# A change to a kernel

A Trainium2 kernel in raw Bass. Each change is traced through the code before it is run; then its result is given, and at the end why.

## The inputs

From the reference program:

~~~python
D_MODEL = 1024
BATCH = 1
SEQ = 128
DEPTH = 2
DEC_BATCH = 1
DEC_SEQ = 1024
PAST_LEN = 128
GRID_W = 64
HEAD_DIM = 64
ROPE_PAIRS = HEAD_DIM // 4
ROPE_THETA = 10000.0
Q_BLOCK = 128
EPS = 1e-6
DA_HEADS = 4
DA_VDIM = 2 * HEAD_DIM
DA_QK_W = DA_HEADS * 2 * HEAD_DIM
DA_W = DA_HEADS * DA_VDIM
ML_HEADS = 4
ML_DIM = 128
ML_W = ML_HEADS * ML_DIM
ML_CHUNK = 128
N_GATES = 2 * 2 * ML_HEADS
EVEN_WIDTHS = (DA_QK_W, DA_QK_W, DA_W, ML_W, ML_W, ML_W, ML_W, N_GATES)
EVEN_IN = 2 * DA_QK_W + DA_W + 4 * ML_W + N_GATES
MIX_W = DA_W + ML_W
GQA_Q_HEADS = 16
GQA_KV_HEADS = 4
GQA_GROUP = GQA_Q_HEADS // GQA_KV_HEADS
ODD_WIDTHS = (GQA_Q_HEADS * HEAD_DIM, GQA_KV_HEADS * HEAD_DIM, GQA_KV_HEADS * HEAD_DIM)
ODD_IN = (GQA_Q_HEADS + 2 * GQA_KV_HEADS) * HEAD_DIM
D_FF = -(-8 * D_MODEL // (3 * 256)) * 256
N_EVEN = (DEPTH + 1) // 2
N_ODD = DEPTH // 2
F32 = jnp.float32
kernel_name = 'hybrid_flow_diffattn_mlstm_gqa_step'
~~~

The reference program's inputs, by name, type and shape:

~~~text
x_prompt: float32 [1, 128, 1024]
x_sample: float32 [1, 1024, 1024]
c: float32 [1, 1024]
cache_da_k: float32 [1, 1, 128, 4, 2, 64]
cache_da_v: float32 [1, 1, 128, 4, 128]
state_mlstm_C: float32 [1, 1, 2, 4, 128, 128]
state_mlstm_n: float32 [1, 1, 2, 4, 128]
state_mlstm_m: float32 [1, 1, 2, 4]
cache_gqa_k: float32 [1, 1, 128, 4, 64]
cache_gqa_v: float32 [1, 1, 128, 4, 64]
c_ctx: float32 [1024]
norm1: float32 [2, 1024]
norm2: float32 [2, 1024]
w_mod: float32 [2, 1024, 6144]
b_mod: float32 [2, 6144]
w_in_even: float32 [1, 1024, 3600]
b_gate_even: float32 [1, 2, 2, 4]
qk_gain_even: float32 [1, 2, 2, 64]
lam_even: float32 [1, 4, 64]
da_norm_even: float32 [1, 128]
ml_norm_even: float32 [1, 128]
w_out_even: float32 [1, 1024, 1024]
w_in_odd: float32 [1, 1024, 1536]
qk_gain_odd: float32 [1, 2, 64]
w_out_odd: float32 [1, 1024, 1024]
w_ffn_in: float32 [2, 1024, 5632]
w_ffn_out: float32 [2, 2816, 1024]
~~~

## The kernel

This version passes the check below. Parts that the changes do not touch are left out, as marked.

~~~python
from contextlib import ExitStack
import numpy as np
import concourse.bass as bass
from concourse import mybir
F32 = mybir.dt.float32
F32R = mybir.dt.float32r
ACT = mybir.ActivationFunctionType
ALU = mybir.AluOpType
AX = mybir.AxisListType
P = 128
D = 1024
KB = D // P
NT = 9
NL = NT - 1
TOK = NT * P
HD = 64
# ... lines 17 to 20 left out
MOD_CHUNKS = N_MOD // 512
EPS = 1e-6
# ... lines 23 to 39 left out
class Link:
    def __init__(self, eng, sem, base=0):
        self.eng, self.sem, self.base, self.n = eng, sem, base, 0
    def __call__(self, ins):
        ins.then_inc(self.sem, 1)
        self.n += 1
        self.eng.wait_ge(self.sem, self.base + self.n)
class Program:
# ... lines 48 to 52 left out
    def sem(self, name):
        if self.cleared:
            handle = self.cleared.pop()
        else:
            handle = self.stack.enter_context(self.nc.semaphore(name + f"_{len(self.sems)}"))
            self.sems.append(handle)
        self.counting.append(handle)
        return handle
# ... lines 61 to 81 left out
    def sb(self, stack, name, shape, dt=F32):
        self.n_buf += 1
        return stack.enter_context(self.nc.sbuf_tensor(f"{name}_{self.n_buf}", shape, dt))
    def ps(self, stack, name, shape):
        self.n_buf += 1
        return stack.enter_context(self.nc.psum_tensor(f"{name}_{self.n_buf}", shape, F32))
    def par(self, name):
        a, b = PAR[name]
        return self.params[:, a:b]
    def load_parameters(self):
        nc = self.nc
        loaded, own, silu = self.sem("par_loaded"), self.sem("par_vector"), self.sem("par_scalar")
# ... lines 94 to 126 left out
        HALVES = 2 * MOD_CHUNKS * 2
        loaded = [self.sem(f"mod_loaded{i}") for i in range(4)]
        w_hi_done, w_lo_done, product, row_read, turned, own, split, acc_read = (
            self.sem("mod_" + x) for x in ("w_hi", "w_lo", "product", "row_read", "turned", "vector", "cond_split", "acc_read"))
# ... lines 131 to 149 left out
                    def body(layer, c, parity, again):
                        for h in range(2):
                            n = (layer * MOD_CHUNKS + c) * 2 + h
                            slot = 2 * parity + h
                            if again:
                                sync.wait_ge(w_lo_done, n - 3)
                            sync.dma_start(raw[:, slot], w_mod[layer, c, h]).then_inc(loaded[slot], 16)
# ... lines 157 to 159 left out
                    def body(layer, c, parity, again):
                        chunk = layer * MOD_CHUNKS + c
                        for h in range(2):
                            slot = 2 * parity + h
                            act.wait_ge(loaded[slot], (c - parity) * 8 + (layer * (MOD_CHUNKS // 2) + 1) * 16)
                            if again:
                                act.wait_ge(product, chunk - 1)
                            nc.scalar.activation(hi[:, slot], raw[:, slot], ACT.Copy).then_inc(w_hi_done, 1)
# ... lines 168 to 174 left out
                    def body(layer, c, parity, again):
                        chunk = layer * MOD_CHUNKS + c
                        for h in range(2):
                            slot = 2 * parity + h
                            dve.wait_ge(w_hi_done, chunk * 2 + h + 1)
                            nc.vector.tensor_tensor(lo[:, slot], raw[:, slot], hi[:, slot].bitcast(F32), ALU.subtract).then_inc(w_lo_done, 1)
                        dve.wait_ge(product, chunk + 1)
                        if again:
                            dve.wait_ge(turned, chunk - 1)
                        nc.vector.tensor_copy(row[:, parity], rbank[:, parity]).then_inc(row_read, 1)
# ... lines 185 to 235 left out
    def norm(self, layer, which):
        nc = self.nc
        scale, shift = self.norm_scale[layer][which], self.mod[layer][:, 24 * which:24 * which + 8, :]
        gate = self.mod[layer][:, 24 * which + 16:24 * which + 24, :]
        first = layer == 0 and which == 0
# ... lines 241 to 244 left out
        stored = self.sem("x_stored")
        squared, rms, normed, turned = (self.sem(f"norm_{x}") for x in ("squared", "rms", "normed", "turned"))
        scaled, split, rpow, gate_turned, gate_read = (self.sem(f"norm_{x}") for x in ("scaled", "split", "pow", "gate_turned", "gate_read"))
        x = self.x
        NB, NH = 4, 3
        with ExitStack() as s:
# ... lines 251 to 255 left out
            with nc.Block() as block:
# ... lines 257 to 265 left out
                def _(act):
# ... lines 267 to 270 left out
                    for n, (t0, cnt, k) in enumerate(items):
# ... lines 272 to 275 left out
                        nc.scalar.activation(h[:, n % NH, 0:cnt * P], bank[:, n % NB, 0:cnt * P], ACT.Identity,
                                             scale=scale[:, k, c:c + 1], bias=shift[:, k, c:c + 1]).then_inc(scaled, 1)
# ... lines 278 to 306 left out
    def gate_rows(self, layer, which, out):
# ... lines 308 to 310 left out
        with ExitStack() as s:
            bank = self.ps(s, "gate_bank", [P, 4, 512])
            with nc.Block() as block:
                @block.tensor
                def _(pe):
                    for n in range(4):
                        for j in range(4):
                            k = 4 * (n % 2) + j
                            mm = nc.tensor.transpose(bank[:, n, j * P:(j + 1) * P],
                                                     gate[:, k, n // 2:n // 2 + 1].to_broadcast([P, P]), self.ident)
                        mm.then_inc(turned, 1)
                @block.scalar
                def _(act):
# ... lines 324 to 336 stand in the diff
        gate_loaded, gate_split, gate_out = self.sem("wg_loaded"), self.sem("wg_split"), self.sem("gates_out")
        def over_chunks(eng, body):
            body(0, 0, False)
            if chunks > 1:
# ... lines 341 to 345 left out
            if chunks > 2 and chunks % 2:
                body(chunks - 1, 0, True)
        with ExitStack() as s:
            raw = self.sb(s, "w_raw", [P, RAW, 4 * 512])
# ... lines 350 to 355 stand in the diff
                wg_lo = self.sb(s, "wg_lo", [P, KB * N_GATES], F32R)
            bank = self.ps(s, "tile_sum", [P, 3, 512])
            gbank = self.ps(s, "gates_sum", [P, 512]) if gates else None
            with nc.Block() as block:
                @block.sync
                def _(sync):
# ... lines 362 to 367 left out
                    if residual is not None:
                        src = self.t["x"] if residual["first"] else self.t["x_kept"]
                        sync.dma_start(self.x[:], src).then_inc(x_back, 16)
                    def body(c, parity, again):
                        last = isinstance(c, int) and c == chunks - 1
                        if not last:
                            for h in range(2):
                                sync.wait_ge(lo_done, c * 2 + (h + 3 - RAW))
# ... lines 376 to 406 stand in the diff
                    def tile(acc, t, rhs, wait):
                        for k in range(KB):
                            if wait is not None and k % 4 == 0:
# ... lines 410 to 416 left out
                    def body(c, parity, again):
# ... lines 418 to 424 stand in the diff
                                pe.wait_ge(tile_read, c * NT + (t - 2))
                            mm = tile(bank[:, t % 3], t, rhs,
                                      (lambda h: pe.wait_ge(lo_done, c * 2 + h + 1)) if t == 0 else None)
                            mm.then_inc(tile_done, 1)
                    over_chunks(pe, body)
                    if gates:
# ... lines 431 to 435 left out
                        mm.then_inc(tile_done, 1)
                @block.vector
                def _(dve):
                    if gates:
                        dve.wait_ge(gate_split, 1)
# ... lines 441 to 456 stand in the diff
                                if not fresh or t >= OB:
                                    dve.wait_ge(gated, c * NT + t - OB + 1)
                                nc.vector.tensor_tensor(ob[:, slot], bank[:, t % 3],
                                                        residual["gate"][:, 0 if t == 0 else 1, cols], ALU.mult).then_inc(tile_read, 1)
                                dve.wait_ge(tile_read, c * NT + t + 1)
                                nc.vector.tensor_tensor(self.x[:, t, cols], self.x[:, t, cols], ob[:, slot],
                                                        ALU.add).then_inc(gated, 1)
# ... lines 464 to 469 left out
    def feed_forward(self, layer, gate_rows):
# ... lines 471 to 484 left out
        with ExitStack() as s:
# ... lines 486 to 496 left out
            with nc.Block() as block:
# ... lines 498 to 503 left out
                    def body(g, first, last):
                        for j, (u, nxt) in enumerate(TURN[:2] if last else TURN):
                            sync.wait_ge(lo_done, g * UNITS + (4 + j - RAW + 1))
                            sync.dma_start(raw[:, (4 + j) % RAW], w[layer, g + nxt, u]).then_inc(loaded[(4 + j) % RAW], 16)
# ... lines 508 to 548 left out
                    def body(g, first, last):
                        for j, (u, nxt) in enumerate(TURN[:2] if last else TURN):
                            make(g * UNITS + 4 + j + 1, (4 + j) % RAW, u)
                        for m in range(18):
                            if not first:
                                pool.wait_ge(added, g * 18 + m - 17)
                            add(g, m)
                    over_groups(pool, body)
                @block.tensor
                def _(pe):
# ... lines 559 to 575 left out
                    def body(g, first, last):
# ... lines 577 to 586 left out
                        for m in range(18):
                            t, half = m // 2, m % 2
# ... lines 589 to 600 left out
                def _(dve):
                    def body(g, first, last):
# ... lines 603 to 614 left out
                        for m in range(18):
                            t, half = m // 2, m % 2
# ... lines 617 to 622 left out
    def attention(self, diff, src):
        nc = self.nc
        QH = 8 if diff else 16
        KH = 8 if diff else 4
        VH, VW = (4, 128) if diff else (4, 64)
        QW, KW, VF = QH * HD, KH * HD, VH * VW
        KVW = KW + VF
        NKB = NT + 1
        HEADS = 4 if diff else 16
# ... lines 632 to 639 stand in the diff
        s = ExitStack()
# ... lines 641 to 742 stand in the diff
                    low = KS[HD:P, :, NT, :]
                    nc.vector.tensor_tensor(low, ck[HD:P, :].rearrange("p (h k) -> p h k", h=KH), low.bitcast(F32),
                                            ALU.subtract).then_inc(k_lo, 1)
# ... lines 746 to 782 stand in the diff
            pmix = self.sb(s2, "probs_mixed", [P, 9 * P]) if diff else None
# ... lines 784 to 798 left out
            qbank = self.ps(s2, "q_bank", [P, 2, P])
            HALVES = QW // 512
# ... lines 801 to 803 left out
            def before(t, first):
                return {k: 0 if first else first_n[k] + (t - 1) * latent_n[k] for k in first_n}
            def over_tiles(eng, body):
                body(0, True, False)
                with eng.Fori(1, NT - 1) as t:
                    body(t, False, False)
                body(NT - 1, False, True)
            with nc.Block() as block:
                @block.sync
# ... lines 813 to 842 stand in the diff
                        b = before(t, first)
                        ch, w = (1, P) if first else (3, CW)
                        blocks = 1 if first else 3
                        def turn_pair(j):
# ... lines 847 to 853 stand in the diff
                            key_map = m if diff else m // 4
# ... lines 855 to 892 left out
                        def values(h):
                            pe.wait_ge(p_done if diff else e_done, b["head"] + h + 1 if diff else b["s"] + ch * (h + 1))
                            if diff and not first and h == 0:
                                pe.wait_ge(on_lo, t)
                            turn_probs(h, 0)
                            for c in range(ch):
# ... lines 899 to 905 stand in the diff
                            if h > 0:
                                values(h - 1)
                            if diff:
                                scores(h * NM + 1)
                            j = h + 1 if diff else h // 2 + 1
# ... lines 911 to 920 left out
                def _(act):
                    def body(t, first, last):
                        b = before(t, first)
                        ch, w = (1, P) if first else (3, CW)
                        def pair(j):
# ... lines 926 to 929 left out
                        def exps(m):
# ... lines 931 to 937 left out
                            for c in range(ch):
                                n = m * ch + c
                                acc = dict(accum_out=sums[:, m % 2, c:c + 1]) if diff else {}
                                nc.scalar.activation(pbuf[:, m % 2, c * w:(c + 1) * w], sbank[:, n % 4, 0:w], ACT.Exp,
                                                     bias=nb[:, m % 2:m % 2 + 1], scale=HD ** -0.5, **acc).then_inc(e_done, 1)
                        def probs_hi(h):
                            for c in range(ch):
                                n = h * ch + c
                                act.wait_ge(pt_turned, b["tr"] + n + 1)
# ... lines 947 to 957 stand in the diff
# ... lines 958 to 960 left out
                            j = h + 1 if diff else h // 2 + 1
                            if (diff or h % 2 == 0) and j < PAIRS:
                                pair(j)
                        probs_hi(HEADS - 1)
                        if diff:
                            act.wait_ge(on_turned, t + 1)
                            nc.scalar.activation(self.hi[:, 0:4, bass.ds(t * P, P)], tbank[:, 0].rearrange("p (a b) -> p a b", a=4),
                                                 ACT.Copy).then_inc(on_hi, 1)
                    over_tiles(act, body)
                @block.vector
                def _(dve):
                    def per_tile(first):
# ... lines 973 to 986 stand in the diff
                            nc.vector.tensor_tensor(qT_lo[:, j % 2], qbank[:], qT_hi[:, j % 2].bitcast(F32), ALU.subtract).then_inc(q_lo, 1)
# ... lines 988 to 1015 left out
                        def finish(h):
# ... lines 1017 to 1021 left out
                            else:
                                mine = slice(HD * (h % 2), HD * (h % 2) + HD)
                                cols = bass.ds(t * P, P)
                                link(nc.vector.reciprocal(rT[:], obank[HD:P, 0:P]))
                                nc.vector.tensor_tensor(oT[mine], obank[0:HD, 0:P], rT[:], ALU.mult).then_inc(o_read, 1)
                                dve.wait_ge(o_read, b["head"] + h + 1)
# ... lines 1028 to 1036 stand in the diff
                                if h > 0:
# ... lines 1038 to 1047 left out
                                    finish(h - 1)
# ... lines 1049 to 1057 stand in the diff
                            probs_lo(HEADS - 1, c)
                        finish(HEADS - 1)
                        if diff:
# ... lines 1061 to 1065 left out
                            nc.vector.tensor_tensor(on[:], on[:], st[:, 2, :, None].broadcast_to([P, 4, P]), ALU.mult).then_inc(o_normed, 1)
                            dve.wait_ge(o_normed, 2 * t + 1)
                            nc.vector.tensor_tensor(on[:], on[:], self.da_gain[:, None, :].broadcast_to([P, 4, P]), ALU.mult).then_inc(o_normed, 1)
                            dve.wait_ge(on_hi, t + 1)
# ... lines 1070 to 1076 stand in the diff
        nc = self.nc
        R = 36
        padded, turned, own, act_own, cols_turned, cols_read, stored, row_zero = (
            self.sem("mg_" + x) for x in ("padded", "turned", "vector", "scalar", "cols_turned", "cols_read", "stored", "row_zero"))
        NQ = 6
        with ExitStack() as s:
# ... lines 1083 to 1094 left out
            with nc.Block() as block:
                @block.vector
                def _(dve):
# ... lines 1098 to 1100 left out
                    for d in range(2):
                        for k in range(2):
                            last = nc.vector.tensor_copy(gp[:, :, k, 32 * d:32 * d + 4], g[:, :, d, k])
# ... lines 1104 to 1181 left out
    def mlstm(self, src):
# ... lines 1183 to 1189 left out
        ST = self.sb(s, "ml_scores", [P, NT, H * P])
        hs = self.sb(s, "ml_h", [P, NT, H, W])
        CT = self.sb(s, "ml_state", [P, 2, H, AUG])
        q_loaded = [self.sem(f"mq_loaded{i}") for i in range(2)]
# ... lines 1194 to 1262 left out
        own, state_done, h_turn, h_done, arg_done = (self.sem("ml_" + x) for x in ("vector", "state_done", "h_turn", "h_done", "arg_done"))
# ... lines 1264 to 1359 left out
                    def body(n, d, tile, first):
                        act.wait_ge(arg_done, n + 1)
                        for h in range(H):
                            cols = slice(h * P, (h + 1) * P)
                            nc.scalar.activation(wt[:, d, cols], arg[:, d, cols], ACT.Exp, bias=col[:, d, A, h:h + 1]).then_inc(w_done, 1)
# ... lines 1365 to 1402 left out
        own, squares, powed, sig, ready, turned, hi_done, lo_done = (self.sem("mo_" + x) for x in
            ("vector", "squares", "pow", "sigmoid", "ready", "turned", "hi", "lo"))
# ... lines 1405 to 1440 left out
                    def low(t):
                        dve.wait_ge(hi_done, t + 1)
                        cols = slice(t * P, (t + 1) * P)
                        nc.vector.tensor_tensor(self.lo[:, 4:8, cols], bank[:, t % 2].rearrange("p (a b) -> p a b", a=4),
                                                self.hi[:, 4:8, cols].bitcast(F32), ALU.subtract).then_inc(lo_done, 1)
# ... lines 1446 to 1465 left out
    def store_result(self):
        stored = self.sem("y_stored")
# ... lines 1468 to 1472 left out
    def build(self):
        nc, s, t = self.nc, self.stack, self.t
        self.params = self.sb(s, "params", [P, N_PAR])
        self.ident = self.par("ident")
# ... lines 1477 to 1479 left out
        self.minus_half = self.sb(s, "minus_half", [P, NT * ML_H])
# ... lines 1481 to 1485 left out
        with s:
# ... lines 1487 to 1490 left out
                self.norm(0, 0)
# ... lines 1492 to 1498 stand in the diff
            self.clear_semaphores()
            with ExitStack() as s1:
                self.x = self.sb(s1, "x", [P, NT, D])
# ... lines 1502 to 1508 stand in the diff
                self.half_layer(1, t["w_out_odd"], False)
# ... lines 1510 to 1592 left out
~~~

## The check

Each version is built for the chip and then run in the instruction-level simulator with its race detector on. The run must end, and the outputs must be finite and agree with the reference within bounds. A version can fail by a data race, a semaphore race, a deadlock, NaN or inf, wrong values, a read of memory that it has not written, or a refusal by the build. The simulator fills memory that was never written with NaN and refuses most reads of bytes that still belong to an earlier tile.

## Change 1, to the kernel above

~~~diff
--- before.py
+++ after.py
@@ -324,13 +324,15 @@
                     for n in range(4):
                         act.wait_ge(turned, n + 1)
                         nc.scalar.activation(out[:, n // 2, 512 * (n % 2):512 * (n % 2) + 512], bank[:, n], ACT.Copy).then_inc(read, 1)
-    def project(self, weights, chunks, out=None, gates=False, residual=None):
+    def project(self, weights, chunks, out=None, gates=False, residual=None, normed=()):
         nc = self.nc
         RAW = 2 if residual is None else 1
         raw_loaded = [self.sem(f"w_loaded{h}") for h in range(RAW)]
         hi_done, lo_done = self.sem("w_hi_done"), self.sem("w_lo_done")
         tile_done, tile_read = self.sem("tile_done"), self.sem("tile_read")
-        OB = 3 if out is not None else 2
+        OB = NT if out is not None else 2
+        squared, summed, powed, scaled, gained, roped, own = (self.sem("qk_" + x) for x in
+            ("squared", "summed", "pow", "scaled", "gained", "roped", "vector"))
         stored = [self.sem(f"tile_stored{i}") for i in range(OB)]
         x_back = self.sem("x_back")
         gated = self.sem("tile_gated")
@@ -350,6 +352,13 @@
             hi = self.sb(s, "w_hi", [P, 2, 2, 4 * 512], F32R)
             lo = self.sb(s, "w_lo", [P, 2, 2, 4 * 512], F32R)
             ob = self.sb(s, "tile_out", [P, OB, 512])
+            if normed:
+                sq = self.sb(s, "qk_squares", [P, 2, 512])
+                turn_a = self.sb(s, "rotary_first", [P, 2, 256])
+                turn_b = self.sb(s, "rotary_second", [P, 2, 256])
+                total = self.sb(s, "qk_sums", [P, 8])
+                ss = self.sb(s, "qk_mean_squares", [P, 2, 8])
+                rstd = self.sb(s, "qk_rstd", [P, 2, 8])
             if gates:
                 wg = self.sb(s, "wg", [P, KB * N_GATES])
                 wg_hi = self.sb(s, "wg_hi", [P, KB * N_GATES], F32R)
@@ -376,31 +385,69 @@
                                 sync.dma_start(raw[:, h % RAW], weights[c + 1, h]).then_inc(raw_loaded[h % RAW], 16)
                         if out is not None:
                             for t in range(NT):
-                                sync.wait_ge(tile_read, c * NT + t + 1)
-                                sync.dma_start(out[c, t], ob[:, t % OB]).then_inc(stored[t % OB], 16)
+                                if not (isinstance(c, int) and c < len(normed)):
+                                    sync.wait_ge(tile_read, c * NT + t + 1)
+                                elif t == 0:
+                                    sync.wait_ge(gained, c * NT + 1)
+                                else:
+                                    sync.wait_ge(roped, c * NL + t)
+                                sync.dma_start(out[c, t], ob[:, t]).then_inc(stored[t], 16)
                     over_chunks(sync, body)
                     if out is not None:
                         for i in range(OB):
-                            sync.wait_ge(stored[i], 16 * 3 * chunks)
+                            sync.wait_ge(stored[i], 16 * chunks)
                 @block.scalar
                 def _(act):
                     if gates:
                         act.wait_ge(gate_loaded, 16)
                         nc.scalar.activation(wg_hi[:], wg[:], ACT.Copy).then_inc(gate_split, 1)
-                    def body(c, parity, again):
+                    def high(c, parity, again):
                         for h in range(2):
                             act.wait_ge(raw_loaded[h % RAW], (c + 1) * 16 if RAW == 2 else (c * 2 + h + 1) * 16)
                             if again:
                                 act.wait_ge(tile_done, (c - 1) * NT)
                             nc.scalar.activation(hi[:, parity, h], raw[:, h % RAW], ACT.Copy).then_inc(hi_done, 1)
+                    def body(c, parity, again):
+                        fixed = isinstance(c, int)
+                        if not (fixed and c == chunks - 1):
+                            high(c + 1, 1 - parity, not (fixed and c == 0))
+                        if fixed and c < len(normed):
+                            w = normed[c][0] * HD
+                            for t in range(NT):
+                                n = c * NT + t
+                                act.wait_ge(tile_done, n + 1)
+                                if n >= 2:
+                                    act.wait_ge(summed, n - 1)
+                                nc.scalar.activation(sq[:, n % 2, 0:w], bank[:, t % 3, 0:w], ACT.Square).then_inc(squared, 1)
+                    high(0, 0, False)
                     over_chunks(act, body)
                 @block.gpsimd
                 def _(pool):
-                    def body(c, parity, again):
+                    def low(c, parity):
                         for h in range(2):
                             pool.wait_ge(hi_done, c * 2 + h + 1)
                             pool.tensor_tensor(lo[:, parity, h], raw[:, h % RAW], hi[:, parity, h].bitcast(F32),
                                                ALU.subtract).then_inc(lo_done, 1)
+                    def gain(c, t):
+                        heads, g, gw = normed[c]
+                        n = c * NT + t
+                        pool.wait_ge(scaled, n + 1)
+                        x = ob[:, t, 0:heads * HD].rearrange("p (h g) -> p h g", g=gw)
+                        pool.tensor_tensor(x, x, g[:, None, :].broadcast_to([P, heads * HD // gw, gw]), ALU.mult).then_inc(gained, 1)
+                    def body(c, parity, again):
+                        fixed = isinstance(c, int)
+                        if not (fixed and c == chunks - 1):
+                            low(c + 1, 1 - parity)
+                        if fixed and c < len(normed):
+                            for t in range(NT):
+                                n, heads = c * NT + t, normed[c][0]
+                                pool.wait_ge(summed, n + 1)
+                                pool.tensor_tensor(rstd[:, n % 2, 0:heads], ss[:, n % 2, 0:heads], self.minus_half[:, 0:heads],
+                                                   ALU.pow).then_inc(powed, 1)
+                                if t > 0:
+                                    gain(c, t - 1)
+                            gain(c, NT - 1)
+                    low(0, 0)
                     over_chunks(pool, body)
                 @block.tensor
                 def _(pe):
@@ -418,7 +465,11 @@
                         def rhs(k):
                             cols = slice((k % 4) * 512, (k % 4 + 1) * 512)
                             return hi[:, parity, k // 4, cols], lo[:, parity, k // 4, cols]
+                        fixed = isinstance(c, int)
+                        before = min(c, len(normed)) if fixed else len(normed)
                         for t in range(NT):
+                            if before * NT + t - 2 > 0 and (t < 3 or (fixed and c < len(normed))) and normed:
+                                pe.wait_ge(squared, min(before * NT + t - 2, len(normed) * NT))
                             if t >= 3:
                                 pe.wait_ge(tile_read, c * NT + t - 2)
                             elif not (isinstance(c, int) and c == 0):
@@ -441,16 +492,57 @@
                         nc.vector.tensor_tensor(wg_lo[:], wg[:], wg_hi[:].bitcast(F32), ALU.subtract).then_inc(gate_out, 1)
                     if residual is not None:
                         dve.wait_ge(x_back, 16)
+                    link = Link(dve, own)
+                    def take(c, t, fresh):
+                        if not fresh:
+                            dve.wait_ge(stored[t], 16 * c)
+                        nc.vector.tensor_copy(ob[:, t], bank[:, t % 3]).then_inc(tile_read, 1)
+                    def sum_squares(c, t):
+                        n, heads = c * NT + t, normed[c][0]
+                        dve.wait_ge(squared, n + 1)
+                        link(nc.vector.tensor_reduce(total[:, 0:heads], sq[:, n % 2, 0:heads * HD].rearrange("p (h d) -> p h d", d=HD),
+                                                     AX.X, ALU.add))
+                        nc.vector.tensor_scalar(ss[:, n % 2, 0:heads], total[:, 0:heads], 1.0 / HD, EPS, ALU.mult, ALU.add).then_inc(summed, 1)
+                    def scale(c, t):
+                        n, heads = c * NT + t, normed[c][0]
+                        dve.wait_ge(powed, n + 1)
+                        dve.wait_ge(tile_read, n + 1)
+                        x = ob[:, t, 0:heads * HD].rearrange("p (h d) -> p h d", d=HD)
+                        nc.vector.tensor_tensor(x, x, rstd[:, n % 2, 0:heads, None].broadcast_to([P, heads, HD]), ALU.mult).then_inc(scaled, 1)
+                    def rotary(c, t):
+                        heads = normed[c][0]
+                        dve.wait_ge(gained, c * NT + t + 1)
+                        tab = slice((t - 1) * 32, t * 32)
+                        x = ob[:, t, 0:heads * HD].rearrange("p (h a j f) -> p j h a f", a=2, j=2, f=16)
+                        cs, sn = (self.par(v)[:, tab].rearrange("p (a f) -> p a f", a=2)[:, None].broadcast_to([P, heads, 2, 16])
+                                  for v in ("cos", "sin"))
+                        a, b, d, e = (v[:, i, 0:heads * 32].rearrange("p (h a f) -> p h a f", a=2, f=16)
+                                      for v in (turn_a, turn_b) for i in range(2))
+                        if c + t > 1:
+                            dve.wait_ge(roped, c * NL + t - 1)
+                        nc.vector.tensor_tensor(a, x[:, 0], cs, ALU.mult)
+                        nc.vector.tensor_tensor(b, x[:, 1], sn, ALU.mult)
+                        nc.vector.tensor_tensor(d, x[:, 0], sn, ALU.mult)
+                        link(nc.vector.tensor_tensor(e, x[:, 1], cs, ALU.mult))
+                        nc.vector.tensor_tensor(x[:, 0], a, b, ALU.subtract)
+                        nc.vector.tensor_tensor(x[:, 1], d, e, ALU.add).then_inc(roped, 1)
                     def body(c, parity, again):
                         fresh = isinstance(c, int) and c == 0
+                        if isinstance(c, int) and c < len(normed):
+                            for t in range(NT + 2):
+                                if t < NT:
+                                    dve.wait_ge(tile_done, c * NT + t + 1)
+                                    take(c, t, fresh)
+                                    sum_squares(c, t)
+                                if 1 <= t <= NT:
+                                    scale(c, t - 1)
+                                if t >= 3:
+                                    rotary(c, t - 2)
+                            return
                         for t in range(NT):
                             dve.wait_ge(tile_done, c * NT + t + 1)
                             if out is not None:
-                                if t >= OB:
-                                    dve.wait_ge(stored[t % OB], 16 * (3 * c + t // OB))
-                                elif not fresh:
-                                    dve.wait_ge(stored[t % OB], 16 * (3 * c))
-                                nc.vector.tensor_copy(ob[:, t % OB], bank[:, t % 3]).then_inc(tile_read, 1)
+                                take(c, t, fresh)
                             else:
                                 cols = slice(c * 512, (c + 1) * 512)
                                 slot = (c * NT + t) % OB
@@ -632,8 +724,6 @@
         NM = 2 if diff else 1
         MAPS, PAIRS = HEADS * NM, QH // 2
         CW = 3 * P
-        ngain = 2 if diff else 1
-        gain = self.par("gain_even" if diff else "gain_odd")
         suffix = "even" if diff else "odd"
         key_cache, value_cache = self.t["cache_k_" + suffix], self.t["cache_v_" + suffix]
         new_k, new_v = self.t["new_k_" + suffix], self.t["new_v_" + suffix]
@@ -641,102 +731,50 @@
         KS = self.sb(s, "keys_stacked", [P, KH, NKB, P], F32R)
         VHI = self.sb(s, "values_hi", [P, NKB, VH, P], F32R)
         VLO = self.sb(s, "values_lo", [P, NKB, VH, VW], F32R)
-        work = self.sb(s, "norm_work", [P, QW])
-        work2 = self.sb(s, "norm_work2", [P, QW])
-        ss = self.sb(s, "norm_squares", [P, 16])
-        ssum = self.sb(s, "norm_sums", [P, 16])
-        rstd = self.sb(s, "norm_rstd", [P, 16])
-        def normed(pool, link, buf, heads, which, sq_ready, reduced, count, ready):
-            w = heads * HD
-            view = buf.rearrange("p (h d) -> p h d", d=HD)
-            pool.tensor_tensor(work[:, 0:w], buf, buf, ALU.mult).then_inc(sq_ready, 1)
-            pool.wait_ge(reduced, count)
-            link(pool.tensor_tensor(rstd[:, 0:heads], ss[:, 0:heads], self.minus_half[:, 0:heads], ALU.pow))
-            link(pool.tensor_tensor(view, view, rstd[:, 0:heads, None].broadcast_to([P, heads, HD]), ALU.mult))
-            g = gain[:, which * ngain * HD:(which + 1) * ngain * HD]
-            byg = buf.rearrange("p (h g) -> p h g", g=ngain * HD)
-            last = pool.tensor_tensor(byg, byg, g[:, None, :].broadcast_to([P, heads // ngain, ngain * HD]), ALU.mult)
-            if ready is not None:
-                last.then_inc(ready, 1)
-            else:
-                link(last)
-        def rotary(pool, link, buf, heads, cs, sn, ready):
-            w = heads * 32
-            x = buf.rearrange("p (h a j f) -> p j h a f", a=2, j=2, f=16)
-            x0, x1 = x[:, 0], x[:, 1]
-            cs, sn = (v.rearrange("p (a f) -> p a f", a=2)[:, None].broadcast_to([P, heads, 2, 16]) for v in (cs, sn))
-            half = lambda b, i: b[:, i * w:(i + 1) * w].rearrange("p (h a f) -> p h a f", a=2, f=16)
-            a, b, c, d = half(work, 0), half(work, 1), half(work2, 0), half(work2, 1)
-            pool.tensor_tensor(a, x0, cs, ALU.mult)
-            pool.tensor_tensor(b, x1, sn, ALU.mult)
-            pool.tensor_tensor(c, x0, sn, ALU.mult)
-            link(pool.tensor_tensor(d, x1, cs, ALU.mult))
-            pool.tensor_tensor(x0, a, b, ALU.subtract)
-            pool.tensor_tensor(x1, c, d, ALU.add).then_inc(ready, 1)
-        def sum_squares(dve, link, heads, reduced):
-            w = heads * HD
-            link(nc.vector.tensor_reduce(ssum[:, 0:heads], work[:, 0:w].rearrange("p (h d) -> p h d", d=HD), AX.X, ALU.add))
-            nc.vector.tensor_scalar(ss[:, 0:heads], ssum[:, 0:heads], 1.0 / HD, EPS, ALU.mult, ALU.add).then_inc(reduced, 1)
-        own, sq_ready, reduced, vown = self.sem("kv_pool"), self.sem("kv_squares"), self.sem("kv_reduced"), self.sem("kv_vector")
-        kv_loaded = [self.sem(f"kv_loaded{i}") for i in range(2)]
-        k_ready, doubled, k_turned = self.sem("k_ready"), self.sem("k_doubled"), self.sem("k_turned")
-        k_hi, k_lo, v_hi, v_lo = (self.sem(x) for x in ("k_hi", "k_lo", "v_hi", "v_lo"))
+        kv_loaded = [self.sem(f"kv_loaded{i}") for i in range(3)]
+        k_turned, k_hi, k_lo, v_hi, v_lo = (self.sem(x) for x in ("k_turned", "k_hi", "k_lo", "v_hi", "v_lo"))
         cache_loaded, ones_done, ctx_stored = self.sem("cache_loaded"), self.sem("v_ones"), self.sem("ctx_kv_stored")
         with ExitStack() as s2:
-            kv = self.sb(s2, "kv", [P, 2, KVW])
-            kd = self.sb(s2, "k_double", [P, KH, 2 * HD])
+            v = self.sb(s2, "v", [P, 3, VF])
+            kd = self.sb(s2, "k_double", [P, 3, KH, 2, HD])
             ck = self.sb(s2, "cache_keys", [P, KH * P])
             cvt = self.sb(s2, "cache_values", [P, VF])
             NKBANK = KH // 4
-            kbank = self.ps(s2, "k_banks", [P, NKBANK, 4, P])
-            loads = 2 if diff else 1
+            kbank = self.ps(s2, "k_banks", [P, 2, NKBANK, 4, P])
             heads_of = lambda ap: ap.rearrange("p (h d) -> p h d", h=VH)
+            k_src = (lambda t: src[1, t]) if diff else (lambda t: src[2, t][:, 0:KW])
+            v_src = (lambda t: src[2, t]) if diff else (lambda t: src[2, t][:, KW:KVW])
             with nc.Block() as block:
                 @block.sync
                 def _(sync):
-                    sync.dma_start(ck[:], key_cache).then_inc(cache_loaded, 16)
-                    sync.dma_start(cvt[:], value_cache).then_inc(cache_loaded, 16)
                     for t in range(NT):
-                        if t >= 2:
-                            sync.wait_ge(doubled, t - 1)
-                            sync.wait_ge(v_lo, t - 1)
-                        if t == 2:
-                            sync.wait_ge(ctx_stored, 32)
-                        if diff:
-                            sync.dma_start(kv[:, t % 2, 0:512], src[1, t]).then_inc(kv_loaded[t % 2], 16)
-                            sync.dma_start(kv[:, t % 2, 512:1024], src[2, t]).then_inc(kv_loaded[t % 2], 16)
-                        else:
-                            sync.dma_start(kv[:, t % 2, :], src[2, t]).then_inc(kv_loaded[t % 2], 16)
+                        if t >= 3:
+                            sync.wait_ge(k_turned, t - 2)
+                            sync.wait_ge(v_lo, t - 2)
+                        for j in range(2):
+                            sync.dma_start(kd[:, t % 3, :, j], k_src(t).rearrange("p (h d) -> p h d", d=HD)).then_inc(kv_loaded[t % 3], 16)
+                        sync.dma_start(v[:, t % 3], v_src(t)).then_inc(kv_loaded[t % 3], 16)
                         if t == 0:
-                            sync.wait_ge(k_ready, 1)
-                            sync.dma_start(new_k, kv[:, 0, 0:KW]).then_inc(ctx_stored, 16)
-                            sync.dma_start(new_v, kv[:, 0, KW:KVW]).then_inc(ctx_stored, 16)
+                            sync.dma_start(new_k, k_src(0)).then_inc(ctx_stored, 16)
+                            sync.dma_start(new_v, v_src(0)).then_inc(ctx_stored, 16)
+                            sync.dma_start(ck[:], key_cache).then_inc(cache_loaded, 16)
+                            sync.dma_start(cvt[:], value_cache).then_inc(cache_loaded, 16)
+                    sync.wait_ge(ctx_stored, 32)
                 @block.gpsimd
                 def _(pool):
-                    link = Link(pool, own)
                     if not diff:
                         for b in range(NKB):
                             pool.tensor_copy(VHI[:, b, :, VW:P], self.ones[:, None, 0:VW].broadcast_to([P, VH, VW])).then_inc(ones_done, 1)
-                    for t in range(NT):
-                        pool.wait_ge(kv_loaded[t % 2], 16 * loads * (t // 2 + 1))
-                        normed(pool, link, kv[:, t % 2, 0:KW], KH, 1, sq_ready, reduced, t + 1, k_ready if t == 0 else None)
-                        if t > 0:
-                            tab = slice((t - 1) * 32, t * 32)
-                            rotary(pool, link, kv[:, t % 2, 0:KW], KH, self.par("cos")[:, tab], self.par("sin")[:, tab], k_ready)
-                            pool.wait_ge(k_ready, t + 1)
                 @block.vector
                 def _(dve):
-                    link = Link(dve, vown)
                     for t in range(NT):
-                        dve.wait_ge(sq_ready, t + 1)
-                        sum_squares(dve, link, KH, reduced)
                         dve.wait_ge(v_hi, t + 1)
-                        nc.vector.tensor_tensor(VLO[:, t], heads_of(kv[:, t % 2, KW:KVW]), VHI[:, t, :, 0:VW].bitcast(F32),
+                        nc.vector.tensor_tensor(VLO[:, t], heads_of(v[:, t % 3]), VHI[:, t, :, 0:VW].bitcast(F32),
                                                 ALU.subtract).then_inc(v_lo, 1)
                         for j in range(NKBANK):
                             dve.wait_ge(k_hi, NKBANK * t + j + 1)
                             low = KS[HD:P, 4 * j:4 * j + 4, t, :]
-                            nc.vector.tensor_tensor(low, kbank[HD:P, j], low.bitcast(F32), ALU.subtract).then_inc(k_lo, 1)
+                            nc.vector.tensor_tensor(low, kbank[HD:P, t % 2, j], low.bitcast(F32), ALU.subtract).then_inc(k_lo, 1)
                     dve.wait_ge(v_hi, NT + 1)
                     nc.vector.tensor_tensor(VLO[:, NT], heads_of(cvt[:]), VHI[:, NT, :, 0:VW].bitcast(F32), ALU.subtract).then_inc(v_lo, 1)
                     dve.wait_ge(k_hi, NKBANK * NT + 1)
@@ -746,37 +784,31 @@
                 @block.scalar
                 def _(act):
                     for t in range(NT):
-                        act.wait_ge(kv_loaded[t % 2], 16 * loads * (t // 2 + 1))
-                        nc.scalar.activation(VHI[:, t, :, 0:VW], heads_of(kv[:, t % 2, KW:KVW]), ACT.Copy).then_inc(v_hi, 1)
-                        act.wait_ge(k_ready, t + 1)
-                        if t > 0:
-                            act.wait_ge(k_turned, t)
-                        twice = kv[:, t % 2, 0:KW].rearrange("p (h d) -> p h d", d=HD)[:, :, None, :].broadcast_to([P, KH, 2, HD])
-                        nc.scalar.activation(kd[:].rearrange("p h (j d) -> p h j d", j=2), twice, ACT.Copy).then_inc(doubled, 1)
+                        act.wait_ge(kv_loaded[t % 3], 48 * (t // 3 + 1))
+                        nc.scalar.activation(VHI[:, t, :, 0:VW], heads_of(v[:, t % 3]), ACT.Copy).then_inc(v_hi, 1)
                         act.wait_ge(k_turned, t + 1)
                         for j in range(NKBANK):
-                            nc.scalar.activation(KS[:, 4 * j:4 * j + 4, t, :], kbank[:, j], ACT.Copy).then_inc(k_hi, 1)
+                            nc.scalar.activation(KS[:, 4 * j:4 * j + 4, t, :], kbank[:, t % 2, j], ACT.Copy).then_inc(k_hi, 1)
                     act.wait_ge(cache_loaded, 32)
                     nc.scalar.activation(VHI[:, NT, :, 0:VW], heads_of(cvt[:]), ACT.Copy).then_inc(v_hi, 1)
                     nc.scalar.activation(KS[:, :, NT, :], ck[:].rearrange("p (h k) -> p h k", h=KH), ACT.Copy).then_inc(k_hi, 1)
                 @block.tensor
                 def _(pe):
                     for t in range(NT):
-                        pe.wait_ge(doubled, t + 1)
-                        if t > 0:
-                            pe.wait_ge(k_lo, t * NKBANK)
+                        pe.wait_ge(kv_loaded[t % 3], 48 * (t // 3 + 1))
+                        if t >= 2:
+                            pe.wait_ge(k_lo, (t - 1) * NKBANK)
                         for h in range(KH):
-                            mm = nc.tensor.transpose(kbank[:, h // 4, h % 4], kd[:, h], self.ident)
+                            mm = nc.tensor.transpose(kbank[:, t % 2, h // 4, h % 4],
+                                                     kd[:, t % 3, h].rearrange("p j d -> p (j d)"), self.ident)
                         mm.then_inc(k_turned, 1)
-        own, sq_ready, reduced, vown = self.sem("q_pool"), self.sem("q_squares"), self.sem("q_reduced"), self.sem("q_vector")
-        q_loaded, q_ready, q_doubled = self.sem("q_loaded"), self.sem("q_ready"), self.sem("q_doubled")
+        vown, q_loaded = self.sem("q_vector"), self.sem("q_loaded")
         q_turned, q_hi, q_lo = self.sem("q_turned"), self.sem("q_hi"), self.sem("q_lo")
         s_done, m_done, e_done, p_done = self.sem("scores"), self.sem("maxima"), self.sem("exps"), self.sem("mixed_probs")
         pt_turned, pt_hi, pt_lo, pv_done, o_read = (self.sem(x) for x in ("p_turned", "p_hi", "p_lo", "pv_done", "o_read"))
         o_normed, o_squares, o_pow, on_turned, on_hi, on_lo = (self.sem("o_" + x) for x in ("normed", "squares", "pow", "turned", "hi", "lo"))
         with ExitStack() as s2:
-            q = self.sb(s2, "q", [P, QW])
-            qd = self.sb(s2, "q_double", [P, QH, 2 * HD])
+            qd = self.sb(s2, "q_double", [P, QH, 2, HD])
             qT_hi = self.sb(s2, "qT_hi", [P, 2, 2, P], F32R)
             qT_lo = self.sb(s2, "qT_lo", [P, 2, 2, P], F32R)
             pbuf = self.sb(s2, "probs", [P, 2, 9 * P])
@@ -813,30 +845,18 @@
                 def _(sync):
                     def body(t, first, last):
                         if not first:
-                            sync.wait_ge(q_doubled, t)
+                            sync.wait_ge(q_turned, PAIRS * t)
                         for h in range(HALVES):
-                            sync.dma_start(q[:, h * 512:(h + 1) * 512], src[h, t]).then_inc(q_loaded, 16)
+                            for j in range(2):
+                                sync.dma_start(qd[:, 8 * h:8 * h + 8, j], src[h, t].rearrange("p (h d) -> p h d", d=HD)).then_inc(q_loaded, 16)
                     over_tiles(sync, body)
                 @block.gpsimd
                 def _(pool):
                     def body(t, first, last):
-                        link = Link(pool, own, 0 if first else (t - 1) * 4 + 2)
-                        pool.wait_ge(q_loaded, (t + 1) * 16 * HALVES)
-                        if not first:
-                            pool.wait_ge(q_ready, t)
-                        normed(pool, link, q[:], QH, 0, sq_ready, reduced, t + 1, q_ready if first else None)
-                        if not first:
-                            tab = bass.ds((t - 1) * 32, 32)
-                            rotary(pool, link, q[:], QH, self.par("cos")[:, tab], self.par("sin")[:, tab], q_ready)
-                        assert link.n == (2 if first else 4)
-                        if diff and not first:
-                            heads_rms(t - 1)
-                    def heads_rms(t):
                         pool.wait_ge(o_squares, t + 1)
                         pool.tensor_tensor(st[:, 2], st[:, 1], self.minus_half[:, 0:4], ALU.pow).then_inc(o_pow, 1)
-                    over_tiles(pool, body)
                     if diff:
-                        heads_rms(NT - 1)
+                        over_tiles(pool, body)
                 @block.tensor
                 def _(pe):
                     def body(t, first, last):
@@ -847,7 +867,7 @@
                             if not (first and j == 0):
                                 pe.wait_ge(q_lo, b["pair"] + j)
                             for i in range(2):
-                                mm = nc.tensor.transpose(qbank[:, i], qd[:, 2 * j + i], self.ident)
+                                mm = nc.tensor.transpose(qbank[:, i], qd[:, 2 * j + i].rearrange("p j d -> p (j d)"), self.ident)
                             mm.then_inc(q_turned, 1)
                         def scores(m):
                             pe.wait_ge(q_lo, b["pair"] + m // 2 + 1)
@@ -899,7 +919,7 @@
                                 if c + 1 < ch:
                                     turn_probs(h, c + 1)
                                 product(h, c)
-                        pe.wait_ge(q_doubled, t + 1)
+                        pe.wait_ge(q_loaded, (t + 1) * 32 * HALVES)
                         turn_pair(0)
                         for h in range(HEADS):
                             scores(h * NM)
@@ -947,11 +967,6 @@
                                 if not first or n >= 3:
                                     act.wait_ge(pv_done, b["tr"] + max(0, n - 2))
                                 nc.scalar.activation(pT_hi[:, n % 3, 0:w], tbank[:, n % 2, 0:w], ACT.Copy).then_inc(pt_hi, 1)
-                        act.wait_ge(q_ready, t + 1)
-                        if not first:
-                            act.wait_ge(q_turned, b["pair"])
-                        twice = q[:].rearrange("p (h d) -> p h d", d=HD)[:, :, None, :].broadcast_to([P, QH, 2, HD])
-                        nc.scalar.activation(qd[:].rearrange("p h (j d) -> p h j d", j=2), twice, ACT.Copy).then_inc(q_doubled, 1)
                         pair(0)
                         for h in range(HEADS):
                             if h > 0:
@@ -973,14 +988,13 @@
                         ch = 1 if first else 3
                         n = MAPS * (ch + 1)
                         n += HEADS * (4 if diff else 2)
-                        n += 1
                         if diff:
                             n += 2
                         return n
                     def body(t, first, last):
                         b = before(t, first)
                         ch, w = (1, P) if first else (3, CW)
-                        start = 0 if first else per_tile(True) + 1 + (t - 1) * per_tile(False)
+                        start = 0 if first else per_tile(True) + (t - 1) * per_tile(False)
                         link = Link(dve, vown, start)
                         def pair_lo(j):
                             dve.wait_ge(q_hi, b["pair"] + j + 1)
@@ -1028,9 +1042,6 @@
                                 link(nc.vector.tensor_copy(self.hi[mine, h // 2, cols], oT[mine]))
                                 nc.vector.tensor_tensor(self.lo[mine, h // 2, cols], oT[mine], self.hi[mine, h // 2, cols].bitcast(F32),
                                                         ALU.subtract)
-                        if first:
-                            dve.wait_ge(sq_ready, 1)
-                            sum_squares(dve, link, QH, reduced)
                         pair_lo(0)
                         for h in range(HEADS):
                             if diff:
@@ -1049,9 +1060,6 @@
                             j = h + 1 if diff else h // 2 + 1
                             if (diff or h % 2 == 0) and j < PAIRS:
                                 pair_lo(j)
-                            if h == 1 and not last:
-                                dve.wait_ge(sq_ready, t + 2)
-                                sum_squares(dve, link, QH, reduced)
                         if diff:
                             mix(HEADS - 1)
                         for c in range(ch):
@@ -1070,7 +1078,7 @@
                             cols = bass.ds(t * P, P)
                             nc.vector.tensor_tensor(self.lo[:, 0:4, cols], tbank[:, 0].rearrange("p (a b) -> p a b", a=4),
                                                     self.hi[:, 0:4, cols].bitcast(F32), ALU.subtract).then_inc(on_lo, 1)
-                        assert last or link.n == per_tile(first) + (1 if first else 0), (link.n, per_tile(first))
+                        assert link.n == per_tile(first), (link.n, per_tile(first))
                     over_tiles(dve, body)
         s.close()
     def mlstm_gates(self):
@@ -1492,7 +1500,9 @@
             with ExitStack() as s1:
                 self.gates = self.sb(s1, "gates", [P, NT, N_GATES])
                 self.gate_cols = self.sb(s1, "gate_cols", [P, NT, 6, 2, ML_H])
-                self.project(t["w_in_even"], 7, out=t["mixer_in"], gates=True)
+                gain = self.par("gain_even")
+                self.project(t["w_in_even"], 7, out=t["mixer_in"], gates=True,
+                             normed=[(8, gain[:, 0:2 * HD], 2 * HD), (8, gain[:, 2 * HD:4 * HD], 2 * HD)])
                 self.mlstm_gates()
                 self.mlstm(t["mixer_in"])
             self.attention(True, t["mixer_in"])
@@ -1502,7 +1512,9 @@
                 self.half_layer(0, t["w_out_even"], True)
                 self.clear_semaphores()
                 self.norm(1, 0)
-            self.project(t["w_in_odd"], 3, out=t["mixer_in"])
+            gain = self.par("gain_odd")
+            self.project(t["w_in_odd"], 3, out=t["mixer_in"],
+                         normed=[(8, gain[:, 0:HD], HD), (8, gain[:, 0:HD], HD), (4, gain[:, HD:2 * HD], HD)])
             self.attention(False, t["mixer_in"])
             with ExitStack() as s1:
                 self.x = self.sb(s1, "x", [P, NT, D])
~~~

### Trace

1. The hunks in order.
- `project` signature: `normed=()`, `OB = NT` when `out` is given, seven `qk_` semaphores, nine `stored`.
- Buffers: `sq`, `turn_a`, `turn_b`, `total`, `ss`, `rstd`; `ob` grows from 3 to 9 slots.
- Sync: stores wait on `gained`, `roped` or `tile_read`.
- Scalar: `high(c + 1)` runs one chunk ahead, then `Square` from `bank`.
- Pool: `low(c + 1)` ahead, then `pow` and `gain`.
- PE: a new `squared` wait.
- Vector: `take`, `sum_squares`, `scale`, `rotary`.
- Attention: normalisation and rotary removed; `kd`, `v`, `qd` loaded by DMA; `kbank` doubled; link counts changed.
- `build`: gains are passed to the two input projections.

2. Does weight prefetch keep its order? `high(c+1)` waits `tile_done, (c'-1)*NT`. For c'=2 that is 9, so chunk 0, the last user of parity 0, is done. For c'=1 there is no wait, and the parity is unused. For c'=6 it is 45. Sync loads chunk c+1 after `lo_done` 2c+h+1, which follows both readers of the raw slot. `low` waits `hi_done`, so it inherits the PE order. With `RAW == 1` the waits are 2c+2 and 2c+3, consistent with `(c*2+h+1)*16`. The loop form at 341 to 345 is left out; chunk 1 must arrive as an int for the second norm.

3. Can the four engines block each other in chunk 0? Scalar does `high(0)`, `high(1)`, then squares; the load for chunk 1 precedes sync's stores. Pool does `low(0)`, `low(1)`, `pow(0)`, `pow(1)`, `gain(0)`. Vector at t=1 does `take(1)`, `sum_squares(1)`, then `scale(0)` on `powed` 1. At t=3, `rotary(1)` needs `gained` 2, which Pool issues after `pow(2)`; `summed` 3 came at t=2. At t=10, `rotary(8)` needs `gained` 9 from the trailing `gain(c, NT-1)`. There is no cycle. Chunk 1's `take(0)` needs `stored[0]` 16, and sync has every chunk 0 store behind `gained` 1 and `roped` 1 to 8. This closes.

4. Are the slots reused safely across engines? `sq[n%2]` at n=2 waits `summed` 1, so the reduction of n=0 is finished. `ss` at n=2 follows `scale(0)`, which waited `powed` 1. `rstd` at n=2 waits `summed` 3, issued after `scale(0)` on the in-order Vector queue. `turn_a` and `turn_b` wait `roped` c*8+t-1: 1 at (0,2), 8 at (1,1). These hold.

5. PE overwriting `bank[:, t % 3]`: at (0,3) it waits `squared` 1 and `tile_read` 1; at (1,0) `squared` 7 and `tile_read` 7. In the even projection chunk 2 waits 16, 17, 18 at t=0,1,2, and later tiles have no square to respect. Both readers are finished before the write.

6. Are those two readers ordered against each other? Scalar runs `act.wait_ge(tile_done, n + 1)` and then `ACT.Square` on `bank[:, t % 3, 0:w]`. Vector runs `dve.wait_ge(tile_done, c * NT + t + 1)` and then `tensor_copy(ob[:, t], bank[:, t % 3])`. Each `bank` slot is 512 fp32, exactly one 2 KiB bank, with all four quadrants. At n=0 both wait only for `tile_done` 1, so both can start on the same increment. Scalar's further wait, `summed` n-1, concerns tile n-2; Vector's `stored` wait concerns the old chunk. Neither waits `squared` or `tile_read` of the same tile before reading. The Trainium skill's PSUM page says two engines touching one bank and quadrant at once collide, ScalarE read with VectorE read included, and the readers mostly get wrong data. No printed line separates them. In contrast `low` in the keys waits `k_hi` before reading `kbank`, so that pair is ordered.

7. `total` is a single buffer. `tensor_scalar(n)` reads it, and `tensor_reduce(n+1)` writes it with only `squared` n+2 between; that chain reaches `summed` n at most. The read and the overwrite are on one strict-FIFO engine, read first, which the Vector page describes as not starting until the pipe empties when held. The read-after-write on `total` has the link. This is a weaker doubt than step 6.

8. Operand shapes: `gain` in the even call views 512 columns as four groups of 128; the odd call uses 64-wide gains, and its chunk 2 normalises four heads and leaves columns 256 to 511 as values. `rotary` keeps the removed code's four-axis views, now on Vector, all from partition 0. `minus_half` has 36 columns and needs 8; its fill is in left-out lines. The context tile gets no rotary, as before.

9. Space: raw 16, `hi` 32, `lo` 32, `ob` 18, `sq` 4 and the turns 4 KiB, about 106 KiB before small buffers. The full total needs left-out allocations, so it cannot be formed. The semaphore total likewise depends on unseen lines.

10. Keys: three DMAs per tile give `48 * (t // 3 + 1)`. At t=3 sync waits `k_turned` 1 and `v_lo` 1, freeing slot 0 from PE, Scalar and Vector. `kbank` slot t%2 at t=2 waits `k_lo` NKBANK. The new-key stores read DRAM that `project` finished storing. Both `kd` halves are written before the transpose.

11. Queries: `q_loaded` grows by `32 * HALVES` per tile and PE waits (t+1) times that. Sync reloads after `q_turned` PAIRS*t, so all transposes of the old tile are over. The Vector link loses one count per tile; `start` and the assertion drop it too. Pool keeps `o_squares` t+1 for nine tiles, with no remaining user of `q_ready` in print.

12. Weighing: arithmetic, counters and cross-engine slot reuse follow through. What remains first is step 6: in `project`, from tile 0 of the first normalised chunk, Scalar and Vector read the same PSUM bank on the same release with nothing between. It should occur on nearly every schedule, since both engines wake on one count. The doubt is whether the detector counts two reads; a pass would rest on that. The `total` reuse ranks second. The forecast is an unordered PSUM bank conflict.

Verdict before the run: it fails with a data race (chance of passing: 46 in 100).

### Result

The version failed with a data race.

~~~text
PsumBankConflict: PSUM bank conflict (core 0): Activation READ(tile_sum_46) and the earlier DVE READ(tile_sum_46) both use PSUM bank 0, partitions 0-31, and nothing orders them: the earlier instruction is DVE instruction #148 and engine Activation is only synchronized with DVE instructions through #146.
Prior Instruction I-3083 : DVE TensorCopy wait:S[tile_done_38]>=1 out=[dt.float32@tile_out_36_set:[[4608, 128], [1, 512]]] in=[dt.float32@tile_sum_46_set:[[1536, 128], [1, 512]]]  update:S[tile_read_39]++1
Current Instruction I-1432 : ACT Activation wait:S[tile_done_38]>=1 out=[dt.float32@qk_squares_37_set:[[1024, 128], [1, 512]]] in=[dt.float32@tile_sum_46_set:[[1536, 128], [1, 512]], 0, 1, 0] func=ActivationFunctionType.Square  update:S[qk_squared_40]++1
~~~

## Trying a fix

Step 6 found it: I-3083, Vector's `take`, is DVE #148, while I-1432, Scalar's `Square`, is synchronized only through #146; both wait `tile_done` 1 on PSUM bank 0. Scalar needs `tile_read` `n + 1`, which Vector already signals before it waits `squared` for that tile.

~~~diff
--- before.py
+++ after.py
@@ -417,4 +417,5 @@
                                 n = c * NT + t
                                 act.wait_ge(tile_done, n + 1)
+                                act.wait_ge(tile_read, n + 1)
                                 if n >= 2:
                                     act.wait_ge(summed, n - 1)
~~~

Copy, square and reduction of each tile now form a chain: `take` never waits for its own square, so no cycle appears. The next `take` follows `squared` `n + 1`, so later `tile_read` increments follow Scalar's wait. The chain also orders the reuse of `total` across tiles, step 7's doubt. No buffer or semaphore is added. The remaining risk is a second fault in the rewritten attention or in left-out lines that relied on the removed waits. Chance of passing: 77 in 100.

The patched version passed the check.

The run confirms that `act.wait_ge(tile_read, n + 1)` cures the bank conflict; the patched version was not run on a chip. The kept `tile_done` wait is now implied and adds no order. The patch gives up the overlap of Scalar's square with Vector's copy of the same tile. The added order on `total` was not tested alone. No other unordered pair of readers shows in the printed lines.

## Why change 1 failed

Two engines must not use one PSUM bank and quadrant at once, and two reads count: the rule stands in the check's report and in the Trainium skill's PSUM page. The page measured ScalarE-read with VectorE-read raising an error and mostly returning wrong data, so a chip would be harmed where the reads overlap; not run. Before change 1 the copy was the path's only printed reader of `bank`, and Pool squared from SBUF.

The trace in hindsight. Step 6 decided it, and the report settles step 12's doubt whether two reads count: they do.

Step 11 is false in "loses one count per tile". The removed `sum_squares` calls linked twice in tile 0 (`if first` and `h == 1`), once in each middle tile and not at all in the last. The new `start` and assertion match that.

Step 7 is false in "only `squared` n+2 between": from t=3 on, `rotary`'s `link` also makes Vector wait for an instruction issued after `tensor_scalar(n)` and before the next reduction. Its weaker doubt, the single `total`, is not tested by the reported pair. In the patched version Scalar's `tile_read` wait also orders that reuse, so the pass does not say how the change-1 form would fare there.

Steps 2, 8 and 9 rested partly on left-out lines: the loop form, the fill of `minus_half` and the space total.

To carry over. When a change gives a second engine a read in a PSUM bank and quadrant that another engine already reads, check that the two readers are ordered, by a wait between them or through a chain of waits: sharing the producer's semaphore orders neither, and read with read conflicts within a bank and quadrant.
